# A change to a kernel

A Trainium2 kernel in raw Bass. Each change is traced through the code before it is run; then its result is given, and at the end why.

## The inputs

From the reference program:

~~~python
D_MODEL = 1024
BATCH = 1
SEQ = 256
DEPTH = 2
N_A_LAYERS = DEPTH // 2
N_B_LAYERS = DEPTH - N_A_LAYERS
D_FF = 4 * D_MODEL
NORM_EPS = 1e-6
CHUNK = 128
SGU_WIDTH = D_MODEL
SGU_GROUPS = 8
SGU_GROUP_DIM = SGU_WIDTH // SGU_GROUPS
N_HEADS = 16
N_KV_HEADS = 4
HEADS_PER_GROUP = N_HEADS // N_KV_HEADS
HEAD_DIM = D_MODEL // N_HEADS
CMP_BLOCK = 32
CMP_STRIDE = 16
CMP_HIDDEN = 4 * HEAD_DIM
SEL_BLOCK = 64
N_SELECT = 16
WINDOW = 512
Q_BLOCK = 16
N_BRANCH = 3
FORCE_SCORE = 1e4
DEPTH_2 = 1
GRID_W = 64
CTX_LEN = 256
D_MIX = D_MODEL
GLA_WIDTH = D_MIX // 2
GLA_HEADS = 4
GLA_DV = GLA_WIDTH // GLA_HEADS
GLA_DK = GLA_DV // 2
GLA_QK = GLA_HEADS * GLA_DK
GLA_LOWRANK = 16
GLA_TAU = 16.0
GLA_CHUNK = 64
SC_WIDTH = D_MIX - GLA_WIDTH
D_FF_2 = 2816
EPS = 1e-6
COL_K = 0
COL_V = COL_K + GLA_QK
COL_AF = COL_V + GLA_WIDTH
COL_AB = COL_AF + GLA_LOWRANK
COL_Q = COL_AB + GLA_LOWRANK
COL_OG = COL_Q + GLA_QK
COL_SB = COL_OG + GLA_WIDTH
COL_SC = COL_SB + SC_WIDTH
def setup_inputs(seed=0):
    out = dict(first_inputs(seed))
    for name, value in second_inputs(seed + 1).items():
        if name != "x":
            out[name + "_2"] = value
    return out
def setup_inputs(seed=0):
    import zlib
    import numpy as np
    out = dict(_drawn_inputs(seed))
    spreads = {}
    factors = {'a_ln_b': 3.484,
     'cmp_b1': 5.343,
     'cmp_b2': 3.077,
     'ctx_2': 3.372,
     'b_ada_2': 4.681,
     'g_post_mix_2': 3.356,
     'g_post_ffn_2': 3.361,
     'b_af_2': 5.338,
     'b_ab_2': 5.387,
     'g_head_2': 8.0,
     'b_sc_2': 32.502,
     'b_cf_2': 8.0}
    for name, (base, spread) in spreads.items():
        noise = np.random.default_rng([zlib.crc32(name.encode()), seed]).standard_normal(out[name].shape)
        drawn = base * np.exp(spread * noise) if base else spread * noise
        out[name] = jnp.asarray(drawn.astype(out[name].dtype))
    for name, factor in factors.items():
        out[name] = (out[name] * factor).astype(out[name].dtype)
    return out
~~~

## The kernel

This version passes the check below. Parts that the changes do not touch are left out, as marked.

~~~python
import concourse.bass as bass
from concourse import mybir
F32 = mybir.dt.float32
F32R = mybir.dt.float32r
BF16 = mybir.dt.bfloat16
I8 = mybir.dt.int8
ALU = mybir.AluOpType
ACT = mybir.ActivationFunctionType
AX = mybir.AxisListType
P = 128
T = 256
D = 1024
KT = D // P
# ... lines 14 to 18 left out
H_PLACE = 192
# ... lines 20 to 57 left out
    def last_use(self, bank, before=None):
# ... lines 59 to 64 left out
def build(nc, I, out, upto="ffn2"):
# ... lines 66 to 133 left out
    def ffn_loads(f):
        pl.restart()
        win, wout = I["ff_w_in"][f], I["ff_w_out"][f]
        M_FF[f] = pl.m(cols(win, 0))
        pl.m(cols(win, 256))
        for c in range(16):
            pl.m(rows(wout, 2 * c), 0)
            ada_loads(FF_ADA[f][c])
            if c < 14:
                pl.m(cols(win, 256 * (c + 2)))
    if has("ffn0"):
        ffn_loads(0)
    if has("attn"):
        pl.restart()
        kv_cols = lambda j: cols(I["kv_w"], 256 * j)
        M_KC = pl.m(kv_cols(0))
        ada_loads(4)
        M_VC, M_KS = [pl.m(kv_cols(j)) for j in (1, 2)]
        late = []
        q_cols = [(cols(I["b_w_in"][0], 256 * c), 1, CH) for c in range(4)]
        for n, (src, mids, width) in enumerate([(kv_cols(j), 1, CH) for j in (4, 3, 5)] + q_cols[0:1] +
                                               [(rows(I["cmp_w1"][j], 8 * c, 8), 0, CH) for j in range(2) for c in range(2)] +
                                               q_cols[1:2] + [(cols(I["b_w_in"][0], 1024, 48), 1, 384)] + q_cols[2:4]):
            ada_loads(1 if n < 4 or n >= 8 else 0)
            if n == 10:
                pl.turn += 2
            late.append(pl.m(src, mids, width))
        M_KW, M_VS, M_VW = late[:3]
        M_Q, M_CW, M_GT = [late[3], late[8], *late[10:12]], [late[4:6], late[6:8]], late[9]
        M_BO = [pl.m(rows(I["b_w_out"][0], 2 * j), 0) for j in range(4)]
        ada_loads(4)
    if has("ffn1"):
        ffn_loads(1)
    if has("gla"):
        pl.restart()
        w2 = I["w_in_2"][0]
        M_K2 = pl.m(cols(w2, 0), 2)
        pl.bank[-1] = ADA_BANK
        M_AL = pl.m(cols(w2, 768, 128), 2, 1024)
        w2k = w2.rearrange("(k p) n -> p k n", p=P)
        M_V2 = [pl.m(w2k[:, 4 * j:4 * j + 4, 256:768], 0) for j in range(2)]
        V2_CTX = pl.mids(2)
        V2_X = pl.mids(2)
        M_Q2 = pl.m(cols(w2, 800))
        M_SC = [pl.m(cols(w2, 2080 + 256 * j)) for j in range(2)]
        M_SX = [pl.m(cols(w2, 2592 + 256 * j)) for j in range(2)]
        M_SB = [pl.m(cols(w2, 1568 + 256 * j)) for j in range(2)]
        M_OG = [pl.m(cols(w2, 1056 + 256 * j)) for j in range(2)]
        WO_ORDER = (2, 3, 0, 1)
        M_WO = [pl.m(rows(I["w_out_2"][0], 2 * j), 0) for j in WO_ORDER]
        ada_loads(4)
        O_BANKS, MS_BANKS = [5, 2], [7, pl.bank[pl.um[M_OG[1]]]]
    if has("ffn2"):
        wup, wdn = I["w_up_2"][0], I["w_down_2"][0]
        CF = wdn.shape[0] // 256
        FF2 = 256 * CF
        M_UP, M_GA, M_DN = [0] * CF, [0] * CF, [0] * CF
        M_UP[0], M_GA[0] = pl.m(cols(wup, 0), 0), pl.m(cols(wup, FF2), 0)
        for c in range(CF):
            if c + 1 < CF:
                M_UP[c + 1] = pl.m(cols(wup, 256 * (c + 1)), 0)
                M_GA[c + 1] = pl.m(cols(wup, FF2 + 256 * (c + 1)), 0)
            M_DN[c] = pl.m(rows(wdn, 2 * c), 0)
    NM, NN = len(pl.nm), len(pl.src)
    at = [16512]
    def place(pos, nbytes):
        unit = 128 if nbytes >= 512 else 32
        return (pos + unit - 1) // unit * unit
    def take(nbytes):
        o = place(at[0], nbytes)
        at[0] = o + (nbytes + 31) // 32 * 32
        return o
    def sb(name, shape, dt=F32, off=None):
        size = 1
        for s in shape[1:]:
            size *= s
        size *= {F32: 4, F32R: 4, BF16: 2, I8: 1}[dt]
        return nc.alloc_sbuf_tensor_at(name, shape, dt, offset=take(size) if off is None else off)
    raw = sb("raw", [P, RAW, CH])
    whi_at = at[0]
# ... lines 214 to 220 stand in the diff
    gh, gl = gcat[:, :, 0, :], gcat[:, :, 1, :]
    oS = take(24576)
    yg = sb("yg", [P, 2, D], F32, oS)
    diag2 = sb("diag2", [P, 2, KT, P], F32R, oS)
    diag2_gla = sb("diag2_gla", [P, 2, KT, P], F32R, oS + 4096)
    diag2_att = sb("diag2_att", [P, 2, KT, P], F32R, oK + 8192)
    t32 = sb("t32", [P, KT, T], F32, oS + 8192)
    h32 = sb("h32", [P, KT, T], F32, oS + 16384)
    gain = sb("gain", [P, D], F32, oS + 16384)
    junk = [t32[:, 2 * i:2 * i + 2, :].rearrange("p k t -> p (k t)") for i in range(4)]
    ident = sb("ident", [P, P])
    xd = sb("xd", [P, 2, P])
    onesm = sb("onesm", [P, P])
    one1 = sb("one1", [P, 256])
    oner = sb("oner", [P, P], F32R)
    eps = sb("eps", [P, 1])
    zb = sb("zb", [P, 512], BF16)
    NV = [96, 107, 99, 99, 112, 48]
    V_ORDER = (0, 4, 1, 2, 3, 5)
    V0 = [sum(NV[:i]) for i in range(7)]
    vec = sb("vec", [P, V0[6]])
    mod = sb("mod", [P, 16, 16])
    coef = sb("coef", [P, 14, KT])
    coef2 = sb("coef2", [P, 2, KT], F32R)
    csil = sb("csil", [P, 24])
    cpad = sb("cpad", [P, 2, KT, 32])
    stage = sb("stage", [P, 512])
    sel2 = sb("sel2", [P, 2])
    one33 = sb("one33", [P, 33])
    ssy = sb("ssy", [P, 2, 2])
    ssx = sb("ssx", [P, 2, 2])
    ssc = sb("ssc", [P, 2, 2])
    sv = sb("sv", [P, 3, 2])
    root = sb("root", [P, 2])
    dull = sb("dull", [P, 1])
    rsy = sb("rsy", [P, 2])
    oP = whi_at + 256 + (at[0] - whi_at - 256 + 511) // 512 * 512
    LIMIT = 229368
    acc = [sb("acc_wide", [P, 2048], F32, (LIMIT - 8192) // 128 * 128), sb("acc_gate", [P, 1024], F32, (LIMIT - 8192 - 4096) // 128 * 128)]
    offsets = {}
    def region(base, end):
        pos = [base]
        def f(name, shape, dt=F32):
            size = 1
            for s in shape[1:]:
                size *= s
            size *= {F32: 4, F32R: 4, BF16: 2, I8: 1}[dt]
            o = place(pos[0], size)
            pos[0] = o + (size + 31) // 32 * 32
            assert pos[0] <= end, (name, pos[0], end)
            offsets[name] = o
            return nc.alloc_sbuf_tensor_at(name, shape, dt, offset=o)
        return f
    r = region(oP, LIMIT)
    wT = r("wT", [P, 8, P])
    bs_b = r("bs_b", [P, 8, P])
    lng = r("lng", [P, D])
    lnb = r("lnb", [P, D])
    ws = r("ws", [P, 8, P])
    bst = r("bst", [P, 2, 2, 6])
    mv = r("mv", [P, 2, 2])
    lr = r("lr", [P, 4, 2])
    rK = region(oK, oK + 16384)
    v_tm = rK("v_tm", [P, 2, D])
    u_fm = rK("u_fm", [P, KT, T])
    vrow = sb("vrow", [P, 6, P], F32, oS + 16384)
# ... lines 287 to 294 stand in the diff
    kw = r("kw", [P, NG, T])
    HD1 = HD + 1
    v_s = r("v_s", [P, 2, NG, HD1])
    v_w = r("v_w", [P, 2, NG, HD1])
    cmask = r("cmask", [P, T])
    cmm = r("cmm", [P, 2, NCP])
    cm01 = r("cm01", [P, 2, NCP])
    gate = r("gate", [P, 2, 48])
    gate_fm = r("gate_fm", [48, T])
    hid = r("hid", [P, 2, 2, 60])
    ht = r("ht", [NG * NC, 2, T])
    w2k = r("w2k", [P, 2, P])
    w2v = r("w2v", [P, 2, HD])
    b2k = r("b2k", [P, 1])
    b2v = r("b2v", [P, HD])
    vcs = r("vcs", [P, NG, HD1])
    mx = r("mx", [P, 2, 2, 4])
    nb = r("nb", [P, 2, 2, 4])
    cmx = r("cmx", [P, 4])
    rec = r("rec", [P, 2, 6])
    cf = r("cf", [P, 2, 6])
    kv_fm = r("kv_fm", [P, 4, T])
    ks_fm, kw_fm = kv_fm[:, 0:2, :], kv_fm[:, 2:4, :]
    qT = sb("qT", [P, KT, T], F32, oK)
    pp = [sb("pp_even", [P, 2, 768], F32, oK + 8192), sb("pp_odd", [P, 2, 768], F32, oS + 16384)]
    bsh = [sb(f"bsh{j}", [P, NG, T], F32, oS + 8192 + 4096 * j) for j in range(2)]
    pts = sb("pts", [P, 2, 1024], F32, oS + 8192)
    rS = region(oS, oS + 8192)
    om = rS("om", [P, 2, 2, 3, HD])
    osum = rS("osum", [P, 2, 2, HD])
    o_tm = rS("o_tm", [P, 2, 2, 2, HD])
    pcm = rS("pcm", [P, 2, 2, 2, 32])
    rS = region(oS + 16384, oS + 24576)
    blk = rS("blk", [P, 16, NG, NC])
    kc_fm = rS("kc_fm", [P, 2, T])
    vc_fm = rS("vc_fm", [P, 2, T])
    WIN = NG * NC
    bw = [sb(f"bw{j}", [P, 2 * 16 * WIN + P - WIN], F32R, (oS, oK + 8192)[j]) for j in range(2)]
    GHD = 4
    r = region(oP, LIMIT)
    qk = r("qk", [P, 4, T])
    kctx = r("kctx", [P, 2, T])
    vx = r("vx", [P, 2, 512])
    vctx = r("vctx", [P, 2, 512])
    alx = r("alx", [98, T], F32R)
    alc = r("alc", [98, T], F32R)
    wab = r("wab", [98, 512])
    st = r("st", [P, 2, 2, P])
    wab2 = sb("wab2", [98, 512], F32R, offsets["st"])
    trif = r("trif", [P, P])
    trib = r("trib", [P, P])
    lmask = r("lmask", [P, 7, P], I8)
    tot = r("tot", [P, 2])
    eb_c = r("eb_c", [P, 4, T])
    ctx_tm = sb("ctx_tm", [P, 2, D], F32, oS)
    rK = region(oK, oK + 16384)
    gc = rK("gc", [P, 2, 512])
    wc = rK("wc", [P, 2, 512])
    gx = rK("gx", [P, 4, T])
    bx = rK("bx", [P, 4, T])
    a_x = sb("a_x", [P, 2, 2, 2, P], F32, oK)
    a_d = sb("a_d", [P, 2, 2, 2, P], F32, oK + 4096)
    qi = sb("qi", [P, 4, T], F32, oK + 8192)
    r4 = sb("r4", [P, 4, T], F32, oK + 4096)
    v4 = sb("v4", [P, 4, T], F32, oK + 8192)
    n4 = sb("n4", [P, 4, T], F32, oK + 12288)
    rS = region(oS, oS + 24576)
    og = rS("og", [P, 4, T])
    sbt = rS("sbt", [P, 4, T])
    ct = rS("ct", [P, 4, T])
    sct = rS("sct", [P, 4, T])
    eb = rS("eb", [P, 2, 4, T])
    ebs = [eb[:, 0, :, :], eb[:, 1, :, :], eb_c[:, :, :], vctx[:, :, :].rearrange("p a (b t) -> p (a b) t", t=T)]
    cv = sb("cv", [P, 4, 2, T], F32R, (LIMIT - 8192) // 128 * 128)
    cvh, cvl = cv[:, :, 0, :], cv[:, :, 1, :]
    o2 = sb("o2", [P, 4, T], F32, oS + 16384)
    o4 = sb("o4", [P, 4, T], F32, oS + 20480)
    r = region(oP, LIMIT)
    ut = r("ut", [P, 2, T])
    cvt = r("cvt", [P, 2, T])
# ... lines 375 to 382 left out
    def four_times(buf, slot):
        return four(buf, slot)[:, :, 0:1, :].broadcast_to([P, KT, 4, 32])
# ... lines 385 to 423 left out
    s_fsq, s_fh, s_fact = sem("ffn_squared"), sem("ffn_hi"), sem("ffn_act_ready")
# ... lines 425 to 437 left out
    s_wz, s_wab, s_gm3 = sem("gate_weights_zeroed"), sem("gate_weights_loaded"), sem("gla_masks_ready")
# ... lines 439 to 497 left out
    with block:
# ... lines 499 to 541 left out
        def _(act):
# ... lines 543 to 637 left out
            def modulate(o, c, shift, transposed, banks=X_BANKS, kts=range(KT)):
# ... lines 639 to 686 left out
            def ffn(f, u):
                m0, c0 = M_FF[f], 16 * f
                u0 = pl.um[m0]
                def epi(c):
                    m = m0 + (2 * c - 1 if c else 0)
                    act.wait_ge(s_mm, m + 1)
                    if c0 + c > 0:
                        act.wait_ge(s_fh, c0 + c)
                        act.wait_ge(s_fsq, c0 + c)
                    act.activation(fr[:, :], ps[pl.bank[u0 + c]][:, :], ACT.Relu).then_inc(s_mid, 1)
                    act.wait_ge(s_mid, u0 + c + 1)
                    if c0 + c > 0:
                        act.wait_ge(s_fact, c0 + c)
                    act.activation(fm[:, :], fr[:, :], ACT.Square).then_inc(s_fsq, 1)
# ... lines 701 to 987 left out
        def _(dve):
# ... lines 989 to 994 left out
            def lo(m):
                dve.wait_ge(s_hi, m + 1)
                w = pl.width[m]
                if has("gla") and m == M_AL:
                    dve.tensor_tensor(four(wlo, m % SPL), four_times(raw, pl.nm[m] % RAW), four(whi, m % SPL), ALU.subtract).then_inc(s_lo, 1)
                    return
                dve.tensor_tensor(wlo[:, m % SPL, 0:w], raw[:, pl.nm[m] % RAW, 0:w], whi[:, m % SPL, 0:w],
                                  ALU.subtract).then_inc(s_lo, 1)
            def lo_half(m, i):
# ... lines 1004 to 1006 left out
                return dve.tensor_tensor(wlo[:, m % SPL, n], raw[:, pl.nm[m] % RAW, n], whi[:, m % SPL, n], ALU.subtract)
# ... lines 1008 to 1112 left out
            def split_h(o, dh, dl, kts=range(KT)):
                def low(kt):
                    dve.wait_ge(s_hh, 8 * o + kt + 1)
                    dve.tensor_tensor(dl[:, kt, :], t32[:, kt, :], dh[:, kt, :], ALU.subtract).then_inc(s_h, 1)
# ... lines 1117 to 1122 left out
            def gain_diag(u, c):
# ... lines 1124 to 1126 left out
                link(dve.tensor_tensor(coef2[:, 1, :], coef[:, c, :], coef2[:, 0, :], ALU.subtract))
# ... lines 1128 to 1171 left out
                dve.wait_ge(s_mod, mods_done(b))
            def vectors(n):
                i = V_ORDER[n]
                dve.wait_ge(s_vT, n + 1)
                r = 0 if n else 8
                dve.tensor_copy(vec[:, V0[i] + r:V0[i + 1]], ps[vec_bank(n)][:, r:NV[i]]).then_inc(s_vec, 1)
            dve.wait_ge(s_c8T, 1)
            dve.tensor_copy(vec[:, 0:8], ps[2][:, 0:8]).then_inc(s_c8v, 1)
            dve.wait_ge(s_const, 6)
            marks = ident[:, :].rearrange("p (g r) -> p g r", r=32)
            dve.tensor_tensor(sel2[:, :], marks[:, 0:2, 0], marks[:, 2:4, 0], ALU.add).then_inc(s_sel, 1)
            dve.wait_ge(s_cpad0, 1)
            dve.wait_ge(s_sg, 1)
            dve.tensor_copy(cpad[:, 0, :, 0], csil[:, 0:8]).then_inc(s_cp, 1)
            vectors(0)
            dve.wait_ge(s_sg, 2)
            dve.tensor_copy(cpad[:, 1, :, 0], csil[:, 8:16]).then_inc(s_cp, 1)
            dve.tensor_copy(cpad[:, 1, :, 1], csil[:, 16:24]).then_inc(s_cp, 1)
            norm_x(0)
            vectors(1)
            dve.wait_ge(s_vec, 2)
            mods(S0X)
            split_h(0, hh, hl, range(4))
            splits(2)
            mods(S0)
            split_h(0, hh, hl, range(4, 8))
            splits(4)
            for n in range(2, 6):
                if n == 4 and has("gmlp"):
                    splits(M_U[0] + 1)
                vectors(n)
            dve.wait_ge(s_vec, 6)
            if has("gmlp"):
                splits(M_U[2] + 1)
                dve.wait_ge(s_mid, pl.um[M_V[3]] + 2)
                for tt in range(2):
                    for f in range(2):
                        link(dve.bn_stats(bst[:, tt, f, :], v_tm[:, tt, 512 * f:512 * f + 512]))
                link(dve.bn_aggr(mv[:, 0, :], bst[:, 0, :, :]))
                link(dve.bn_aggr(mv[:, 1, :], bst[:, 1, :, :]))
                link(dve.tensor_scalar(lr[:, 2, :], mv[:, :, 1], EPS, None, ALU.add))
                dve.reciprocal(lr[:, 0, :], lr[:, 2, :]).then_inc(s_lv, 1)
                splits(M_U[3] + 1)
                dve.wait_ge(s_gm, 64)
                dve.wait_ge(s_lr, 1)
                link(dve.tensor_tensor(lr[:, 3, :], lr[:, 1, :], lr[:, 1, :], ALU.mult))
                link(dve.scalar_tensor_tensor(out=lr[:, 3, :], in0=lr[:, 3, :], scalar=-0.5, in1=lr[:, 2, :], op0=ALU.mult, op1=ALU.mult))
                link(dve.scalar_tensor_tensor(out=lr[:, 2, :], in0=lr[:, 3, :], scalar=1.5, in1=lr[:, 1, :], op0=ALU.add, op1=ALU.mult))
                for tt in range(2):
                    link(dve.tensor_scalar(v_tm[:, tt, :], v_tm[:, tt, :], mv[:, tt, 0:1], lr[:, 2, tt:tt + 1], ALU.subtract, ALU.mult))
                for tt in range(2):
                    link(dve.tensor_tensor(v_tm[:, tt, :], v_tm[:, tt, :], lng[:, :], ALU.mult))
                    dve.tensor_tensor(v_tm[:, tt, :], v_tm[:, tt, :], lnb[:, :], ALU.add).then_inc(s_vn, 1)
                    if tt == 0:
                        mod_sum(G0A)
                mod_coef(G0A)
                gain_diag(U_GMLP, G_N1)
                splits(M_AO[0] + 1)
                dve.wait_ge(s_h, 8)
                dve.wait_ge(s_mid, pl.um[M_U[3]] + 1)
                dve.wait_ge(s_mm, M_U[3] + 1)
                for b in range(4):
                    dve.wait_ge(s_mix, b + 1)
                    bias = bs_b[:, 2 * b:2 * b + 2, :].rearrange("p g (a t) -> p g a t", a=1).broadcast_to([P, 2, 2, P])
                    q = slice(2 * b, 2 * b + 2)
                    link(dve.tensor_tensor(t32[:, q, :].rearrange("p g (a t) -> p g a t", a=2),
                                           ps[4 + b % 3][:, :].rearrange("p (g a t) -> p g a t", g=2, a=2), bias, ALU.add))
                    link(dve.tensor_tensor(h32[:, q, :], t32[:, q, :], u_fm[:, q, :], ALU.mult))
                    link(dve.tensor_copy(hh[:, q, :], h32[:, q, :]))
                    dve.tensor_tensor(hl[:, q, :], h32[:, q, :], hh[:, q, :], ALU.subtract).then_inc(s_oa, 1)
                    if b:
                        splits(M_AO[b] + 1)
                dve.wait_ge(s_oa, 4)
                splits(M_AO[3] + 2)
                if not has("ffn0"):
                    update_x(U_GMLP)
            def ffn(f, u, gain_of):
                m0, c0 = M_FF[f], 16 * f
                mid0 = pl.um[m0]
                def epi(c):
# ... lines 1252 to 1261 stand in the diff
                    if ends_at(f, c - 2) is not None:
                        for b in together(ends_at(f, c - 2)):
                            mods(b)
                    if c == 0 and f == 1:
                        mods(S2)
                    if c == 5 and f == 1 and has("gla"):
                        dve.wait_ge(s_sqc, 4)
                        link(dve.tensor_scalar(sv[:, 1, :], ssc[:, :, 0], 0.25 / D, 0.25 * EPS, ALU.mult, ALU.add))
                        link(dve.scalar_tensor_tensor(out=sv[:, 1, :], in0=ssc[:, :, 1], scalar=0.25 / D, in1=sv[:, 1, :],
                                                      op0=ALU.mult, op1=ALU.add))
                        n_v[0] += 1
                        dve.tensor_copy(sv[:, 0, :], sv[:, 1, :]).then_inc(s_v, 1)
                    if c == 7 and f == 1 and has("gla"):
                        dve.wait_ge(s_root, n_v[0])
                        link(dve.tensor_tensor(sv[:, 2, :], root[:, :], root[:, :], ALU.mult))
                        link(dve.tensor_tensor(sv[:, 2, :], sv[:, 2, :], sv[:, 1, :], ALU.add))
                        link(dve.reciprocal(sv[:, 2, :], sv[:, 2, :]))
                        for tt in range(2):
                            dve.tensor_scalar(ctx_tm[:, tt, :], ctx_tm[:, tt, :], root[:, tt:tt + 1], sv[:, 2, tt:tt + 1], ALU.mult, ALU.mult).then_inc(s_cn, 1)
                    if c in CTX_STEPS and f == 1 and has("gla"):
                        b = CTX_STEPS.index(c)
                        split_h(5, gh, gl, range(2 * b, 2 * b + 2))
                    if c == 12:
                        if f == 1 and has("gla"):
                            dve.wait_ge(s_cT, 4)
                        gain_diag(u, gain_of)
                    if c == 13 and f == 1 and has("gla"):
                        dve.wait_ge(s_wab, 128)
                        link(dve.tensor_copy(wab2[:, :], wab[:, :]))
                        dve.tensor_tensor(wab2[64:96, :], wab[64:96, :], wab2[64:96, :], ALU.subtract)
                        dve.scalar_tensor_tensor(out=wab2[96:98, :], in0=wab2[96:98, :], scalar=ident[96:98, 97:98], in1=wab[96:98, :],
                                                 op0=ALU.mult, op1=ALU.subtract).then_inc(s_wab2, 1)
            if has("ffn0"):
                update_x(U_GMLP, 1, late=S0B)
                split_h(1, hh, hl)
                splits(M_FF[0] + 3)
                ffn(0, U_FF0, G_N3)
            if has("attn"):
                update_x(U_FF0, 2, G1A)
                split_h(2, gh, gl)
                splits(M_KC + 3)
                split_h(3, hh, hl)
                splits(M_VW + 1)
                mods(S2X)
                def compress(j):
                    dve.wait_ge(s_bsh[j], 64)
                    if j:
                        dve.wait_ge(s_mm, M_VW + 1)
                    high, low = (bw[j][:, 16 * WIN * i:16 * WIN * i + 16 * WIN].rearrange("p (i w) -> p i w", w=WIN) for i in range(2))
                    for half in range(2):
                        src = bsh[j][:, :, 16 * half:16 * half + 240].rearrange("p g (c i two) -> p i g c two", c=NC, two=2)[:, :, :, :, 0]
                        pos = vec[:, C_POS + 16 * j + 8 * half:C_POS + 16 * j + 8 * half + 8]
                        pos = pos.rearrange("p (i a b) -> p i a b", a=1, b=1).broadcast_to([P, 8, NG, NC])
                        link(dve.tensor_tensor(blk[:, 8 * half:8 * half + 8, :, :], src, pos, ALU.add))
                    b60 = blk[:, :, :, :].rearrange("p i g c -> p i (g c)")
                    link(dve.tensor_copy(high, b60))
                    dve.tensor_copy(bw[j][:, 32 * WIN:32 * WIN + P - WIN], one1[:, 0:P - WIN])
                    dve.tensor_tensor(low, b60, high, ALU.subtract).then_inc(s_blk, 1)
                    dve.wait_ge(s_blk, j + 1)
                compress(0)
                splits(M_Q[0] + 1)
                compress(1)
                splits(M_Q[2] + 1)
                dve.wait_ge(s_aw, 96)
                dve.wait_ge(s_w2, 1)
                link(dve.memset(kc[:, :, NC:NCP], 0.0))
                dve.tensor_scalar(kc[:, :, 0:NC], ps[0][:, 0:60].rearrange("p (g c) -> p g c", g=NG), b2k[:, 0:1], None, ALU.add)\
                   .then_inc(s_kv, 1)
                bias = b2v[0:64, :].rearrange("p (a n) -> p a n", a=1).broadcast_to([64, NG, HD])
                dve.tensor_tensor(vcs[0:64, :, 0:HD], ps[1][0:64, 0:256].rearrange("p (g n) -> p g n", g=NG), bias, ALU.add)\
                   .then_inc(s_kv, 1)
                dve.memset(pcm[:, :, :, :, :].rearrange("p a h t n -> p (a h t n)"), 0.0).then_inc(s_pcm, 1)
                splits(M_BO[0] + 1)
                dve.wait_ge(s_asm, 3)
                dve.wait_ge(s_kv, 2)
                dve.wait_ge(s_pcm, 1)
                def scores_out(h):
                    p, hp = h // 2, h % 2
                    if hp == 0:
                        dve.wait_ge(s_S, p + 1)
# ... lines 1342 to 1350 left out
                        dve.tensor_tensor(c4, c4, m4, ALU.subtract).then_inc(s_cx, 1)
# ... lines 1352 to 1377 left out
                def low(p):
                    dve.wait_ge(s_oev, p + 1)
                    r_ = lambda a: a[:, p, :].rearrange("p (t n) -> p t n", t=2)
                    dve.tensor_tensor(r_(hl), turned(p), r_(hh), ALU.subtract).then_inc(s_oh, 1)
# ... lines 1382 to 1411 left out
            if has("gla"):
# ... lines 1413 to 1415 left out
                for n, a in enumerate((alx, alc)):
                    dve.wait_ge(s_mid, pl.um[M_AL] + n + 1)
                    dve.tensor_tensor(a[32:64, :], ps[pl.bank[pl.um[M_AL] + n]][32:64, 0:T], a[32:64, :], ALU.subtract).then_inc(s_allo, 1)
# ... lines 1419 to 1423 left out
                for b in range(4):
                    dve.wait_ge(s_la, b + 1)
                    dve.scalar_tensor_tensor(out=gt[b], in0=ps[b][:, :], scalar=0.0, in1=lt[b], op0=ALU.min, op1=ALU.subtract)\
# ... lines 1427 to 1497 left out
                dve.tensor_tensor(cvl, sct[:, :, :], cvh, ALU.subtract).then_inc(s_cv, 1)
# ... lines 1499 to 1508 left out
                def normed_heads(pair):
# ... lines 1510 to 1519 left out
                    dve.tensor_tensor(hl[:, q, :], o_, hh[:, q, :], ALU.subtract).then_inc(s_gs, 1)
# ... lines 1521 to 1528 left out
            if has("ffn2"):
# ... lines 1530 to 1535 left out
                def conv_epi(c):
# ... lines 1537 to 1566 left out
                    dve.tensor_tensor(clo[:, c % 2, :], fa[:, :, :].rearrange("p k t -> p (k t)"), chi[:, c % 2, :], ALU.subtract)\
# ... lines 1568 to 1574 left out
        def _(pe):
# ... lines 1576 to 1627 left out
            def x_transposes(e, tt, kts=range(KT)):
# ... lines 1629 to 1660 left out
            def w_of(m, kts=KT):
# ... lines 1662 to 1665 left out
            def feature_major(m, bank, ah, al, between=None):
                wh, wl = w_of(m)
                for nt in range(wh.shape[2] // P):
# ... lines 1669 to 1672 left out
                    for kt in range(KT):
                        pe.matmul(dst, wh[:, kt, n], ah[:, kt, :], start=kt == 0, stop=False)
                        pe.matmul(dst, wh[:, kt, n], al[:, kt, :], start=False, stop=False)
                        mm = pe.matmul(dst, wl[:, kt, n], ah[:, kt, :], start=False, stop=kt == KT - 1)
                return mm
            def token_major(m, bank, ah, al, between=None):
                wh, wl = w_of(m)
                w = wh.shape[2]
                for tt in range(2):
                    dst = bank[:, w * tt:w * tt + w]
                    t = slice(tt * P, tt * P + P)
                    for kt in range(KT):
# ... lines 1685 to 1688 left out
                        mm = pe.matmul(dst, al[:, kt, t], wh[:, kt, :], start=False, stop=kt == KT - 1)
                return mm
            def first_product(m, bank, ah, al, o, tm=False):
                wh, wl = w_of(m)
                for kt in range(KT):
# ... lines 1694 to 1767 left out
            def ffn(f, o, u, meanwhile=dummies, first=lambda: None):
# ... lines 1769 to 1772 left out
                def squares(c):
                    pe.wait_ge(s_fact, c0 + c + 1)
                    at_ = lambda b: (lambda k, s: b[:, c % 3, T * k + s.start:T * k + s.stop])
                    return at_(fhi), at_(flo)
# ... lines 1777 to 1796 left out
                def squares_ready():
                    pe.wait_ge(s_fact, c0 + 16)
# ... lines 1799 to 1803 left out
                end_of_y(m0 + 30, r14, (at_(fhi), at_(flo)), squares_ready, lambda: ada_cols(ends_at(f, 14)))
# ... lines 1805 to 1829 left out
            def v_tile(j, tt, ready=None, between=None):
# ... lines 1831 to 1845 left out
                for k in range(4):
                    kt = 4 * r + k
                    mm = pe.matmul(dst, hh[:, kt, t], wl[:, k, :], start=False, stop=kt == KT - 1, skip_group_check=True)
# ... lines 1849 to 1910 left out
            if has("attn"):
# ... lines 1912 to 1945 left out
                for kt in range(KT):
# ... lines 1947 to 1949 left out
                    mm = pe.matmul(dst, wl[:, kt, :], hh[:, kt, :], start=False, stop=kt == KT - 1)
# ... lines 1951 to 2061 left out
            if has("gla"):
# ... lines 2063 to 2080 left out
                def values_of(u, ah, al_, token_tile):
                    for j in range(2):
                        split_ready(M_V2[j])
                        wh, wl = w_of(M_V2[j], 4)
                        for tt in range(2):
# ... lines 2086 to 2090 left out
                            for k in range(4):
# ... lines 2092 to 2094 left out
                                mm = pe.matmul(dst, al_[:, kt, t], wh[:, k, :], start=False, stop=kt == KT - 1)
# ... lines 2096 to 2238 left out
        def _(pool):
# ... lines 2240 to 2270 left out
            if has("gla"):
# ... lines 2272 to 2295 left out
                for l in range(8):
# ... lines 2297 to 2307 left out
                    pool.tensor_tensor(eq[:, :, :, right], fw[:, :, :, right], fm_, ALU.subtract)
                    pool.tensor_tensor(ek[:, :, :, left], fm_, fw[:, :, :, left], ALU.subtract)
                    pool.tensor_tensor(eq[:, :, :, left], bm, bw_[:, :, :, left], ALU.subtract)
                    pool.tensor_tensor(ek[:, :, :, right], bw_[:, :, :, right], bm, ALU.subtract).then_inc(s_D, 1)
# ... lines 2312 to 2339 left out
~~~

## The check

Each version is built for the chip and then run in the instruction-level simulator with its race detector on. The run must end, and the outputs must be finite and agree with the reference within bounds. A version can fail by a data race, a semaphore race, a deadlock, NaN or inf, wrong values, a read of memory that it has not written, or a refusal by the build. The simulator fills memory that was never written with NaN and refuses most reads of bytes that still belong to an earlier tile. The race detector takes semaphore waits and drains, with what follows from them, as order. Queue order serves between TensorE's matmuls and transposes, except in the row-tile case below; on another engine it does not order a compute instruction's write after an earlier compute instruction's read, whatever the distance. It also counts as data races, when nothing orders them, two engines on one PSUM bank and 32-partition quadrant, reads included; two matmuls from different row tiles of one tiling mode into one bank and quadrant; and two Pool instructions in which different Q7 cores both read or both write the same 16 partitions, the cores being counted from each operand's start partition. A wait on an engine's compute instruction covers its earlier compute instructions. Most reads of SBUF or PSUM bytes last written under another tensor's name are refused, padding included.

## Change 1, to the kernel above

~~~diff
--- before.py
+++ after.py
@@ -214,7 +214,7 @@
     whi = sb("whi", [P, SPL, CH], F32R)
     wlo = sb("wlo", [P, SPL, CH], F32R)
     x = sb("x", [P, 2, D])
-    hcat = sb("hcat", [P, KT, 2, T], F32R, take(16384 + H_PLACE) + H_PLACE)
+    hcat = sb("hcat", [P, KT, 2 * T + 2], F32R, take(16384 + 192) + 160)[:, :, 0:2 * T].rearrange("p k (a t) -> p k a t", a=2)
     hh, hl = hcat[:, :, 0, :], hcat[:, :, 1, :]
     oK = take(16384 + H_PLACE)
     gcat = sb("gcat", [P, KT, 2, T], F32R, oK + H_PLACE)
@@ -287,8 +287,8 @@
     r = region(oP, LIMIT)
     fr = r("fr", [P, 512])
     fm = r("fm", [P, 512])
-    fhi = r("fhi", [P, 3, 512], F32R)
-    flo = r("flo", [P, 3, 512], F32R)
+    fhi = r("fhi", [P, 3, 512 + 32], F32R)
+    flo = r("flo", [P, 3, 512 + 32], F32R)
     NC, NCP, HD, NG, NH = 15, 16, 64, 4, 16
     r = region(oP, LIMIT - 8192)
     kc = r("kc", [P, NG, NCP + T])
@@ -1252,10 +1252,10 @@
                     dve.wait_ge(s_mid, mid0 + c + 1)
                     if c >= 3:
                         dve.wait_ge(s_mm, m0 + 2 * (c - 3) + 3)
-                    dve.tensor_tensor(fhi[:, c % 3, :], fr[:, :], fr[:, :], ALU.mult).then_inc(s_fh, 1)
+                    dve.tensor_tensor(fhi[:, c % 3, 0:512], fr[:, :], fr[:, :], ALU.mult).then_inc(s_fh, 1)
                     dve.wait_ge(s_fh, c0 + c + 1)
                     dve.wait_ge(s_fsq, c0 + c + 1)
-                    dve.tensor_tensor(flo[:, c % 3, :], fm[:, :], fhi[:, c % 3, :], ALU.subtract).then_inc(s_fact, 1)
+                    dve.tensor_tensor(flo[:, c % 3, 0:512], fm[:, :], fhi[:, c % 3, 0:512], ALU.subtract).then_inc(s_fact, 1)
                 for c in range(16):
                     epi(c)
                     splits(m0 + min(2 * c + 4, 33))
~~~

### Trace

1. Hunks in order.
 - hcat: shape [P, KT, 514] F32R, base moved from +192 to +160 in its reserved slot, then sliced to 512 columns and viewed as (a t). Touches hh and hl.
 - fhi and flo: rows grow from 512 to 544 elements, in the region based at oP.
 - DVE `ffn` epilogue: the fhi and flo accesses are cut to `0:512`. Semaphores are unchanged.

2. Does hcat spill into oK? It takes 8·514·4 = 16448 bytes, so it ends at o+160+16448 = o+16608. `take(16384 + 192)` reserves only 16576 bytes, 32 fewer. The next `take` is above 512 bytes, and o is a multiple of 128, so `place` rounds o+16576 up to o+16640. That is oK, so 32 bytes remain free. oK and everything after it keep their addresses, oP included.

3. Is the view legal? Row kt of hh starts at 160+2056·kt, and hl 1024 bytes later. All are multiples of 4, which the Trainium skill's SBUF page asks of a 4-byte operand. Steps stay inside a partition. The columns 512 and 513 are outside the view, so no access names them through hh or hl. Merging (k a t) would no longer work, but no printed line does that; uses in left-out lines cannot be settled.

4. Operand shapes in the epilogue. `fr[:, :]` and `fm[:, :]` are [P, 512]; the destinations `fhi[:, c % 3, 0:512]` and `flo[:, c % 3, 0:512]` match. PE reads `b[:, c % 3, T * k + s.start:T * k + s.stop]`, with k in 0..1 and T = 256, so at most column 512. The pad columns are neither written nor read.

5. Row reuse. At c = 0, 1, 2 there is no wait; c = 3 waits `s_mm` for m0+3, c = 8 for m0+13, c = 15 for m0+27. The ring still has three rows, so this is unaffected.

6. Space in bytes from oP. fr 0..2048, fm 2048..4096, fhi 3·544·4 = 6528 gives 4096..10624 (a multiple of 128), flo 10624..17152. Formerly flo ended at 16384. The gMLP region alone holds five 4096-byte tensors, 20480, under the same LIMIT, so the assert closes.

7. Does flo now reach acc_gate, at about LIMIT-12288? The attention region sums through cf to 21824, and kv_fm goes 21888..25984, bounded by LIMIT-8192. So LIMIT-12288 is at least oP+21888, above 17152. That closes.

8. What else lives at oP+16384..17152 while the FFN runs? In FFN0, ws lies at 16384..20480 from the gMLP stage, whose results precede FFN0 through `s_mix` and `update_x`; that reuse is of a dead tensor as far as the printed lines show. For the gla region: qk 0..4096, kctx ..6144, vx ..10240, vctx ..14336, alx 14336..15360 (256·4), alc ..16384, wab 16384..18432, st and wab2 18432..20480. So wab began exactly where flo formerly ended.

9. Is wab live during FFN1? Yes: in the DVE `ffn`, at c == 13 with f == 1, `dve.wait_ge(s_wab, 128)` precedes `dve.tensor_copy(wab2[:, :], wab[:, :])`. So the zeroing (`gate_weights_zeroed`) and the loads finish before DVE passes c = 13. They cannot sit before attention's use of those bytes, since hid (15488..16448) and ht (16512..18560) occupy them. The window is therefore after those uses and before c = 13.

10. Which flo rows meet wab? Row pitch is 2176. Row 1 spans 12800..14848 of data. Row 2 starts at 10624+4352 = 14976 and its data ends at 17024. It covers 16384..17024, wab columns 0..159, on partitions 0..97. Row 2 is written at c = 2, 5, 8, 11, 14 and read by PE after `s_fact`.

11. Is there an order? The DVE writes at c = 2, 5, 8, 11 wait on `s_mid`, `s_mm`, `s_fh`, `s_fsq`, none of which is raised by the wab zeroing or loads as printed. The first printed DVE wait on `s_wab` comes at c = 13. The issue lines of the zeroing and the loads are left out; even if they followed an early flo write, no printed edge keeps them behind the PE reads of row 2 through c = 11. The suspicion follows through: flo and wab writes touch the same bytes unordered.

12. Consequences if the run went on: either PE reads flo bytes last written as wab, or the copy at c = 13 reads wab bytes last written as flo, which the simulator refuses. At c = 14 flo overwrites wab again.

13. Forecast. The hcat move closes by the 128-byte rounding. The flo growth fails: its row 2 lies on wab in FFN1. The unordered write pair is met first, as a data race; a refused read under another name is the second possibility, depending on when the loads land.

Verdict before the run: it fails with a data race (chance of passing: 4 in 100).

### Result

The version failed with a data race.

~~~text
RaceCondition: Single-core race (core 0)
WRITE(flo_101) without proper synchronization with prior op WRITE(wab_145) which is Pool instruction #26, but this WRITE is only synchronized with Pool instructions through #25.
Prior Instruction I-11603 :  PL Memset wait:S[chunk_multiplied]>=64 out=[dt.float32@wab_145_set:[[512, 98], [1, 512]]] mode=Const constant=0  update:S[gate_weights_zeroed]++1
Current Instruction I-3485 : DVE TensorTensor wait:S[ffn_squared]>=19 out=[dt.float32r@flo_101_set+1088:[[1632, 128], [1, 512]]] in=[dt.float32@fm_99_set:[[512, 128], [1, 512]], dt.float32r@fhi_100_set+1088:[[1632, 128], [1, 512]]] op=AluOpType.subtract  update:S[ffn_act_ready]++1
~~~

## Trying a fix

Steps 10 and 11 found it: offset +1088 is row 2 of `flo`, `ffn_squared`>=19 is c = 2 of FFN1, and Pool's `wab` memset is unordered. `flo` must end by oP+16384; moving `fm` out frees 2048 bytes against 768, while `wab` and later masks stay put.

~~~diff
--- before.py
+++ after.py
@@ -287,5 +287,5 @@
     r = region(oP, LIMIT)
     fr = r("fr", [P, 512])
-    fm = r("fm", [P, 512])
+    fm = sb("fm", [P, 512], F32, oS + 22528)
     fhi = r("fhi", [P, 3, 512 + 32], F32R)
     flo = r("flo", [P, 3, 512 + 32], F32R)
~~~

`fhi` now spans 2048..8576 and `flo` 8576..15104 from oP, below `wab` at 16384, with padding kept. `fm` takes the last 2048 bytes of the oS block, past `gain` and `pp_odd`. Its printed neighbours there, `h32`, `vc_fm` and `eb`, belong to other stages, likely ordered by matmul waits. The risk is a left-out use of the upper `h32` bytes during an FFN, such as in the context path; that seems less likely than not. Chance of passing: 75 in 100.

The patched version passed the check.

The run confirms that the patch cures the fault: `flo` ends at 15104 with its padding kept, and no wait is added. It gives up only the place of `fm` in the region at oP. The forecast's list of printed neighbours is incomplete: `o4 = sb("o4", [P, 4, T], F32, oS + 20480)` also covers the new `fm`. That the stages were ordered was a guess at left-out lines. The patched version was not run on a chip.

## Why change 1 failed

The deciding rule is the check's: unordered accesses by two engines to the same bytes race when one of them writes. The Trainium skill's architecture overview likewise calls unsynchronised access a real hazard. Before the change no wait protected these lines; the layout did, since `flo` ended exactly where `wab` begins.

A chip could be harmed too (not run): the memset or loads can destroy `flo` data before PE reads it, or `flo` rows can overwrite `wab` before the copy.

The trace in hindsight. The forecast was right. Steps 8 to 11 decided it, and they hold: the region sum that puts `wab` at 16384, row 2 reaching 17024, and the missing wait before c = 13. The recount gives the same numbers, including 18560 for the end of `ht` and 21824 for `cf`.

Step 11 left the place of the zeroing and loads open; the message supplies the zeroing. Step 8's claim that `ws` is dead rests partly on left-out lines; the patched version still lays `flo` up to 15104 only, so it does not test it. Step 3 left unseen uses of the hcat view open; the patched version keeps that view and passes, so the check accepts it. Step 12's wrong-name read was not reached, and its overlap is gone from the patched version.

To carry over. When a tensor in a region grows, sum the offsets of every other region laid over the same base, and check for an order with every access to a tensor that now shares bytes with it. One that is zeroed or loaded early, before its own stage begins, is easily missed.
